# Softmax normalisation on GpSimd: both query tiles of an attention step in one multiply, with the `s_pn` counts and the `stack_k_lo` waits reset to match

A Trainium2 kernel in raw Bass, reviewed for correctness before it was run.

## The reference

~~~python
import math
import jax, jax.numpy as jnp
from jax import lax
import numpy as np
D_MODEL = 1024
BATCH = 1
SEQ = 1024
DEPTH = 2
N_MIXERS = 2
N_CONV = (DEPTH + 1) // 2
N_ATTN = DEPTH // 2
CONV_WIDTH = 3
HEAD_DIM = 64
N_HEADS = D_MODEL // HEAD_DIM
Q_BLOCK = 128
RMS_EPS = 1e-6
kernel_name = "hybrid_shortconv_forgetting_attention"
def _rmsnorm(x, g):
    xf = x.astype(jnp.float32)
    inv = lax.rsqrt(jnp.mean(xf * xf, axis=-1, keepdims=True) + RMS_EPS)
    return (xf * inv * g.astype(jnp.float32)).astype(x.dtype)
def _short_conv_layer(x, norm_g, w_in, conv_w, w_out):
    h = _rmsnorm(x, norm_g)
    proj = jnp.einsum('bsd,de->bse', h, w_in)
    b_g, c_g, xin, z = jnp.split(proj, 4, axis=-1)
    u = c_g * xin
    y = lax.conv_general_dilated(
        u, conv_w[:, None, :].astype(u.dtype),
        window_strides=(1,), padding=[(CONV_WIDTH - 1, 0)],
        dimension_numbers=('NWC', 'WIO', 'NWC'),
        feature_group_count=D_MODEL)
    y = b_g * y * jax.nn.silu(z)
    return x + jnp.einsum('bse,ed->bsd', y, w_out)
def _forgetting_attention(q, k, v, log_f):
    S = q.shape[2]
    c = jnp.cumsum(log_f, axis=-1)
    scale = 1.0 / math.sqrt(HEAD_DIM)
    kpos = jnp.arange(S)
    neg = jnp.finfo(jnp.float32).min
    def block(i):
        start = i * Q_BLOCK
        qb = lax.dynamic_slice_in_dim(q, start, Q_BLOCK, axis=2)
        cb = lax.dynamic_slice_in_dim(c, start, Q_BLOCK, axis=2)
        s = jnp.einsum('bhqd,bhkd->bhqk', qb, k) * scale
        s = s + cb[..., :, None] - c[..., None, :]
        qpos = start + jnp.arange(Q_BLOCK)
        s = jnp.where(kpos[None, :] <= qpos[:, None], s, neg)
        p = jax.nn.softmax(s, axis=-1)
        return jnp.einsum('bhqk,bhkd->bhqd', p, v)
    out = lax.map(block, jnp.arange(S // Q_BLOCK))
    nb, b, h, qn, dh = out.shape
    return jnp.transpose(out, (1, 2, 0, 3, 4)).reshape(b, h, nb * qn, dh)
def _attn_layer(x, norm_g, w_in, b_f, q_g, k_g, w_out):
    B, S, D = x.shape
    h = _rmsnorm(x, norm_g)
    proj = jnp.einsum('bsd,de->bse', h, w_in)
    q = proj[..., 0 * D:1 * D]
    k = proj[..., 1 * D:2 * D]
    v = proj[..., 2 * D:3 * D]
    z = proj[..., 3 * D:4 * D]
    f_logit = proj[..., 4 * D:].astype(jnp.float32) + b_f.astype(jnp.float32)
    to_heads = lambda t: jnp.transpose(t.reshape(B, S, N_HEADS, HEAD_DIM), (0, 2, 1, 3))
    q = _rmsnorm(to_heads(q), q_g).astype(jnp.float32)
    k = _rmsnorm(to_heads(k), k_g).astype(jnp.float32)
    v = to_heads(v).astype(jnp.float32)
    log_f = jnp.transpose(jax.nn.log_sigmoid(f_logit), (0, 2, 1))
    o = _forgetting_attention(q, k, v, log_f)
    o = jnp.transpose(o, (0, 2, 1, 3)).reshape(B, S, D).astype(x.dtype)
    o = o * jax.nn.silu(z)
    return x + jnp.einsum('bse,ed->bsd', o, w_out)
def setup_inputs(seed: int = 0) -> dict:
    key = jax.random.key(seed)
    ks = jax.random.split(key, 12)
    D = D_MODEL
    s_d = D ** -0.5
    x = jax.random.normal(ks[0], (BATCH, SEQ, D), jnp.float32)
    conv_norm_g = 1.0 + 0.02 * jax.random.normal(ks[1], (N_CONV, D), jnp.float32)
    conv_w_in = jax.random.normal(ks[2], (N_CONV, D, 4 * D), jnp.float32) * s_d
    conv_w = jax.random.normal(ks[3], (N_CONV, CONV_WIDTH, D), jnp.float32) * (CONV_WIDTH ** -0.5)
    conv_w_out = jax.random.normal(ks[4], (N_CONV, D, D), jnp.float32) * s_d
    attn_norm_g = 1.0 + 0.02 * jax.random.normal(ks[5], (N_ATTN, D), jnp.float32)
    attn_w_in = jax.random.normal(ks[6], (N_ATTN, D, 4 * D + N_HEADS), jnp.float32) * s_d
    attn_b_f = jax.random.uniform(ks[7], (N_ATTN, N_HEADS), jnp.float32, 1.0, 4.0)
    attn_q_norm_g = 1.0 + 0.02 * jax.random.normal(ks[8], (N_ATTN, HEAD_DIM), jnp.float32)
    attn_k_norm_g = 1.0 + 0.02 * jax.random.normal(ks[9], (N_ATTN, HEAD_DIM), jnp.float32)
    attn_w_out = jax.random.normal(ks[10], (N_ATTN, D, D), jnp.float32) * s_d
    return {"x": x, "conv_norm_g": conv_norm_g, "conv_w_in": conv_w_in, "conv_w": conv_w,
            "conv_w_out": conv_w_out, "attn_norm_g": attn_norm_g, "attn_w_in": attn_w_in,
            "attn_b_f": attn_b_f, "attn_q_norm_g": attn_q_norm_g, "attn_k_norm_g": attn_k_norm_g,
            "attn_w_out": attn_w_out}
def reference(x, conv_norm_g, conv_w_in, conv_w, conv_w_out, attn_norm_g, attn_w_in,
              attn_b_f, attn_q_norm_g, attn_k_norm_g, attn_w_out):
    for i in range(DEPTH):
        j = i // N_MIXERS
        if i % N_MIXERS == 0:
            x = _short_conv_layer(x, conv_norm_g[j], conv_w_in[j], conv_w[j], conv_w_out[j])
        else:
            x = _attn_layer(x, attn_norm_g[j], attn_w_in[j], attn_b_f[j],
                            attn_q_norm_g[j], attn_k_norm_g[j], attn_w_out[j])
    return x
_drawn_inputs = setup_inputs
def setup_inputs(seed=0):
    import zlib
    import numpy as np
    out = dict(_drawn_inputs(seed))
    spreads = {}
    factors = {'attn_norm_g': 7.692, 'attn_q_norm_g': 8.0, 'attn_k_norm_g': 8.0}
    for name, (base, spread) in spreads.items():
        noise = np.random.default_rng([zlib.crc32(name.encode()), seed]).standard_normal(out[name].shape)
        drawn = base * np.exp(spread * noise) if base else spread * noise
        out[name] = __import__('jax').numpy.asarray(drawn.astype(out[name].dtype))
    for name, factor in factors.items():
        out[name] = (out[name] * factor).astype(out[name].dtype)
    return out
~~~

## The kernel before

This version passed the check below.

Parts that the change does not touch are left out, as marked.

~~~python
import concourse.bass as bass
from concourse import mybir
from contextlib import ExitStack
F32 = mybir.dt.float32
F32R = mybir.dt.float32r
BF16 = mybir.dt.bfloat16
ALU = mybir.AluOpType
ACT = mybir.ActivationFunctionType
AX = mybir.AxisListType
P = 128
D = 1024
S = 1024
KT = D // P
NH = 16
DH = D // NH
PAIRS = NH // 2
HALF = S // 2
TAPS = 3
EPS = 1e-6
MASKED = -3.0e38
N_CIN, N_COUT, N_FORGET, N_AIN, N_AOUT = 0, 4 * KT, 5 * KT, 5 * KT + 1, 9 * KT + 1
N_TILES = 10 * KT + 1
CONV_COLUMNS = [1, 2, 3, 0]
ATTN_COLUMNS = [0, 1, 3, 2]
B_PROJ, B_SCORE, B_PT, B_OUT, B_MISC = 0, 2, 4, 6, 7
STEPS = [(x, t) for x in range(2) for t in (3, 2, 1, 0)]
CHUNK0 = [0, 4, 7, 9, 10, 14, 17, 19]
CHUNKS = 20
AHEAD = 4
def counted(value):
    return not isinstance(value, int) or value > 0
def hybrid(nc, x, w_cin, w_cout, w_ain, w_forget, w_aout, conv_gain, conv_taps, attn_gain, b_forget,
           q_gain, k_gain, out):
    x1_dram = nc.dram_tensor("x1_dram", [P, KT, S], F32, kind="Internal").ap()
    c_dram = nc.dram_tensor("c_dram", [NH, 4, S], F32, kind="Internal").ap()
    with ExitStack() as ctx:
        def sb(name, shape, dt=F32, where=ctx):
            return where.enter_context(nc.sbuf_tensor(name, shape, dt))
        def sem(name):
            return ctx.enter_context(nc.semaphore(name))
        ps = ctx.enter_context(nc.psum_tensor("ps", [P, 8, HALF], F32))
# ... lines 42 to 57 left out
        osum = sb("osum", [P, HALF])
        p_small = sb("p_small", [P, 2, 3 * P * 2])
        v_ctx = ExitStack()
        v_t = sb("v_t", [P, S], where=v_ctx)
# ... lines 62 to 81 left out
        denom = sb("denom", [P, 4])
        rdenom = sb("rdenom", [P, 4])
        acc = scr[:, 0:S]
        sq2 = scr[:, S:2 * S]
# ... lines 86 to 101 left out
        v_st = sb("v_st", [P, 2, KT, P], F32R)
        p_big = sb("p_big", [P, 2, S])
        pt_hi = sb("pt_hi", [P, 2, HALF], F32R)
        pt_lo = sb("pt_lo", [P, 2, HALF], F32R)
# ... lines 106 to 152 left out
        s_exp = sem("exp_done")
        s_rd = sem("denominators_inverted")
        s_pn = sem("p_normalised")
        s_ptr = sem("p_transposed")
        s_pth = sem("pt_hi_made")
# ... lines 158 to 304 left out
        def _(pe):
# ... lines 306 to 391 left out
            def transpose_p(it, i, c):
# ... lines 393 to 395 left out
                if c == 0:
                    pe.wait_ge(s_pn, 16 * pair + 2 * i + 2)
                if counted(CHUNKS * pair + g - 1):
                    pe.wait_ge(s_ptl, CHUNKS * pair + g - 1)
                src = p_big if i % 2 == 0 else p_small
                for kp in range(2):
                    for par in range(2):
# ... lines 403 to 555 left out
        def _(act):
            A = nc.scalar.activation
# ... lines 558 to 622 left out
            def forget(part):
                f = p_big[0:NH, 0, :]
                if part == 0:
                    act.wait_ge(s_f, 4)
# ... lines 627 to 639 left out
            def softmax_exp(it, i, par):
                pair = it - 1
                t = STEPS[i][1]
                w = 2 * P * (t + 1)
                col = 2 * (i % 2) + par
                act.wait_ge(s_max, 16 * pair + 2 * i + par + 1)
                if counted(CHUNKS * pair + (CHUNK0[i - 1] if i else 0) - (1 if i == 0 else 0)):
                    act.wait_ge(s_ptr, CHUNKS * pair + (CHUNK0[i - 1] if i else 0) - (1 if i == 0 else 0))
                if counted(16 * pair + 2 * i + par - 3):
                    act.wait_ge(s_rd, 16 * pair + 2 * i + par - 3)
                dst = (p_big if i % 2 == 0 else p_small)[:, par, 0:w]
                if t >= 2:
                    src = ps[:, B_SCORE:B_SCORE + 2, 0:w // 2]
                    dst = dst.rearrange("p (b n) -> p b n", b=2)
                else:
                    src = ps[:, B_SCORE + par, 0:w]
                A(dst, src, ACT.Exp, bias=neg_max[:, col:col + 1],
                  accum_out=denom[:, col:col + 1]).then_inc(s_exp, 1)
            def pt_split(it, g):
                pair = it - 1
# ... lines 660 to 792 left out
        def _(dve):
            v = nc.vector
            TT, TS, STT = v.tensor_tensor, v.tensor_scalar, v.scalar_tensor_tensor
# ... lines 796 to 808 left out
            for c in range(2 * KT):
                h, k = divmod(c, KT)
                dve.wait_ge(s_hh, c + 1)
                STT(h_lo[:, k, halves(h)], x_t[:, k, halves(h)], g1[:, k:k + 1],
                    h_hi[:, k, halves(h)].bitcast(F32), ALU.mult, ALU.subtract).then_inc(s_h, 1)
            dve.wait_ge(s_zero, 1)
            for k in range(KT):
# ... lines 816 to 820 left out
            dve.wait_ge(s_sq1, KT)
            own(TS(gq[:, :], gq[:, :], -0.5 / DH ** 0.5, None, ALU.mult))
            own(TS(gk[:, :], gk[:, :], -0.5, None, ALU.mult))
            def rsqrt(turn):
                for h in range(2):
# ... lines 826 to 828 left out
                t = ubuf[:, 0:S]
                own(TT(t, inv[:, :], inv[:, :], ALU.mult))
                own(STT(t, t, -0.5, mbuf, ALU.mult, ALU.mult))
                own(STT(inv[:, :], t, 1.5, inv[:, :], ALU.add, ALU.mult))
                return v.memset(ubuf[:, 0:2], 0.0).then_inc(s_inv, 1)
            rsqrt(0)
            dve.wait_ge(s_inv, 1)
            with dve.Fori(0, KT) as j:
                base = steps[0] + j * 8
                local = 0
                for t in range(4):
                    for h in range(2):
# ... lines 841 to 843 left out
                        if t == 0:
                            TT(ca[:, hs], ps[:, u, :], inv[:, hs], ALU.mult).then_inc(s_evac, 1)
                        if t == 1:
                            dve.wait_ge(s_evac, 8 * j + h + 1)
                            TT(ubuf[:, 2 + h * HALF:2 + (h + 1) * HALF], ps[:, u, :], ca[:, hs],
                               ALU.mult).then_inc(s_evac, 1)
                            dve.wait_ge(s_u, 2 * j + h + 1)
                            for i in range(TAPS):
                                w = taps[:, TAPS - 1 - i, bass.ds(j, 1)]
                                us = ubuf[:, 2 + h * HALF - i:2 + (h + 1) * HALF - i]
                                if i == 0:
                                    ins = TS(ca[:, hs], us, w, None, ALU.mult)
                                else:
                                    ins = STT(ca[:, hs], us, w, ca[:, hs], ALU.mult, ALU.add)
                                local += 1
                                ins.then_inc(s_dve, 1)
                                dve.wait_ge(s_dve, base + local)
                        if t == 2:
                            TT(gate[:, hs], ps[:, u, :], inv[:, hs], ALU.mult).then_inc(s_evac, 1)
                        if t == 3:
                            TT(yb[:, hs], ps[:, u, :], inv[:, hs], ALU.mult).then_inc(s_evac, 1)
                            dve.wait_ge(s_evac, 8 * j + u + 1)
                            local += 1
                            TT(yb[:, hs], yb[:, hs], ca[:, hs], ALU.mult).then_inc(s_dve, 1)
                            dve.wait_ge(s_dve, base + local)
                            dve.wait_ge(s_gate, 2 * j + h + 1)
                            TT(yb[:, hs], yb[:, hs], gate[:, hs], ALU.mult).then_inc(s_y, 1)
                            dve.wait_ge(s_yhi, 2 * j + h + 1)
                            TT(y_lo[:, j, hs], yb[:, hs],
# ... lines 873 to 875 left out
            with dve.Fori(0, 2) as i:
                base = steps[0] + i * 8
                for t in range(4):
                    for h in range(2):
# ... lines 880 to 885 left out
                        dve.wait_ge(s_evac, 8 * KT + 8 * i + u + 1)
                        TS(h_hi[:, m, hs], x_t[:, m, hs], gain, None, ALU.mult).then_inc(s_dve, 1)
                        dve.wait_ge(s_dve, base + u + 1)
                        STT(h_lo[:, m, hs], x_t[:, m, hs], gain, h_hi[:, m, hs].bitcast(F32),
                            ALU.mult, ALU.subtract).then_inc(s_h, 1)
            steps[0] += 16
            def set_stacks(value, rows):
# ... lines 893 to 901 left out
            def forget(part):
                f, m0, ones = p_big[0:NH, 0, :], p_big[0:NH, 1, :], y2[0:NH, KT - 1, :]
                if part == 0:
                    for h in range(2):
                        dve.wait_ge(s_unit, 2 * N_FORGET + h + 1)
                        ins = TT(f[:, halves(h)], ps[0:NH, 4 + h, :], inv[0:NH, halves(h)], ALU.mult)
                    ins.then_inc(s_f, 1)
                    dve.wait_ge(s_f, 1)
# ... lines 910 to 912 left out
                    dve.wait_ge(s_f, 3)
                    STT(f, m0, 2.0, f, ALU.mult, ALU.subtract).then_inc(s_f, 1)
                if part == 1:
                    dve.wait_ge(s_spill, 16 * KT)
# ... lines 917 to 919 left out
                    dve.wait_ge(s_f, 5)
                    v.tensor_tensor_scan(f, ones, m0, 0.0, ALU.mult, ALU.add).then_inc(s_f, 1)
                if part == 2:
                    dve.wait_ge(s_fa, 3)
# ... lines 924 to 926 left out
            def row_max(it, i, par):
                pair = it - 1
                t = STEPS[i][1]
                w = 2 * P * (t + 1)
                col = 2 * (i % 2) + par
                dve.wait_ge(s_sc, 16 * pair + 2 * i + par + 1)
                if t >= 2:
                    src, ax = ps[:, B_SCORE:B_SCORE + 2, 0:w // 2], AX.XY
                else:
                    src, ax = ps[:, B_SCORE + par, 0:w], AX.X
                v.tensor_reduce(neg_max[:, col:col + 1], src, ax, ALU.max, negate=True).then_inc(s_max, 1)
            def invert(it, i, par):
                pair = it - 1
                col = 2 * (i % 2) + par
                dve.wait_ge(s_exp, 16 * pair + 2 * i + par + 1)
                if counted(16 * pair + 2 * i + par - 3):
                    dve.wait_ge(s_pn, 16 * pair + 2 * i + par - 3)
                v.reciprocal(rdenom[:, col:col + 1], denom[:, col:col + 1]).then_inc(s_rd, 1)
            def pt_low(it, g):
                pair = it - 1
# ... lines 947 to 954 left out
            def out_gate(it, i):
# ... lines 956 to 960 left out
                dst = y2[r:r + DH, pair, halves(1 if t == 2 else 0)]
                TT(dst, osum[r:r + DH, :], dst, ALU.mult).then_inc(s_y2, 1)
            def stack_q_lo(pair, side):
                o, r = DH * side, DH * (1 - side)
                dve.wait_ge(s_qhi, 2 * pair + side + 1)
                TT(q1[r:r + DH, side, :], qn[o:o + DH, :], q1[o:o + DH, side, :].bitcast(F32),
                   ALU.subtract).then_inc(s_stq, 1)
            def v_low(pair, side):
                dve.wait_ge(s_vhi, 2 * pair + side + 1)
                TT(v_st[:, side, :, DH:P], ps[:, B_MISC, :].rearrange("p (k d) -> p k d", d=DH),
                   v_st[:, side, :, 0:DH].bitcast(F32), ALU.subtract).then_inc(s_vlo, 1)
            NEWTON = 3
            def refine(it, u, base, local):
                dst = (qn, kn)[u // 2][:, halves(u % 2)]
                dve.wait_ge(s_guess, 8 * it + 2 * u + 2)
                if counted(2 * it):
                    dve.wait_ge(s_vtr, 2 * it)
                TT(newton[:, :], y0[:, :], y0[:, :], ALU.mult).then_inc(s_dve, 1)
                dve.wait_ge(s_dve, base + local + 1)
                STT(newton[:, :], ps[:, B_MISC, :], EPS, newton[:, :], ALU.add, ALU.mult).then_inc(s_dve, 1)
                dve.wait_ge(s_dve, base + local + 2)
                STT(newton[:, :], newton[:, :], 3.0, y0[:, :], ALU.subtract, ALU.mult).then_inc(s_dve, 1)
                dve.wait_ge(s_dve, base + local + 3)
                STT(dst, dst, (gq, gk)[u // 2][:, :], newton[:, :], ALU.mult, ALU.mult).then_inc(s_qkn, 1)
                return local + NEWTON
            def qk_evac(it, u):
                dve.wait_ge(s_unit, 2 * N_AIN + 8 * it + u + 1)
                if u < 2:
                    if counted(2 * it):
                        dve.wait_ge(s_stq, 2 * it)
                else:
                    if counted(2 * it):
                        dve.wait_ge(s_khi, 2 * it)
                        dve.wait_ge(s_stk, 2 * it)
                TT((qn, kn)[u // 2][:, halves(u % 2)], ps[:, B_PROJ + u % 2, :],
                   inv[:, halves(u % 2)], ALU.mult).then_inc(s_qkraw, 1)
            def vz_evac(it, u):
                h = u % 2
                dve.wait_ge(s_unit, 2 * N_AIN + 8 * it + u + 1)
                if u >= 6:
                    if counted(2 * it):
                        dve.wait_ge(s_vtr, 2 * it)
                    dve.wait_ge(s_qkn, 4 * it + 4)
                    dst = v_t[:, halves(h)]
                else:
                    dst = y2[:, it, halves(h)]
                TT(dst, ps[:, B_PROJ + h, :], inv[:, halves(h)], ALU.mult).then_inc(s_vz, 1)
            def iteration(it, proj, att, before, base):
                local = 0
                for i in range(8):
                    own, at = (it, i - 1) if i else (it - 1, 7)
                    chunks = STEPS[at][1] + 1 if (att and i) or (before and not i) else 0
                    if att:
                        row_max(it, i, 0)
                    if att and i and STEPS[i - 1][1] in (1, 3) and (i >= 2 or before):
                        out_gate(*((it, i - 2) if i >= 2 else (it - 1, 7)))
                    if att and i == 0:
                        vz_evac(it - 1, 7)
                    if proj and 1 <= i <= 4:
                        qk_evac(it, i - 1)
                    if proj and 5 <= i:
                        vz_evac(it, i - 1)
                    if not proj and i > 4:
                        add_ahead(i - 2)
                    if att:
                        invert(it, i, 0)
                    for c in range(min(2, chunks)):
                        pt_low(own, CHUNK0[at] + c)
                    if att and i == 0:
                        v_low(it - 1, 0)
                    if not proj and i == 0:
                        y2_low(0)
                    if att:
                        row_max(it, i, 1)
                    if not proj and i == 1:
                        y2_low(4)
                    if att and proj and i == 0:
                        stack_q_lo(it - 1, 1)
                    if att and i == 1:
                        v_low(it - 1, 1)
                    for c in range(2, chunks):
                        pt_low(own, CHUNK0[at] + c)
                    if not att and i == 1:
                        dve.wait_ge(s_clear, 1)
                        set_stacks(1.0, 4)
                    if att:
                        invert(it, i, 1)
                    if proj and 2 <= i <= 5:
                        local = refine(it, i - 2, base, local)
                    if not att and i in (2, 4, 5):
                        forget((2, 4, 5).index(i))
                    if proj and i == 7:
                        stack_q_lo(it, 0)
                    if not proj and i == 0:
                        y2_low(2)
                    if not proj and i == 1:
                        stack_q_lo(it - 1, 1)
                        y2_low(6)
                    if not proj and 2 <= i <= 4:
                        add_ahead(i - 2)
                    if chunks and STEPS[at][1] % 2 == 0:
                        out_sum(own, at)
                return local
            def y2_low(k):
                dve.wait_ge(s_y2h, k + 1)
                TT(h_lo[:, k, :], y2[:, k, :], h_hi[:, k, :].bitcast(F32), ALU.subtract).then_inc(s_y2v, 1)
            def add_ahead(u):
                m, h = divmod(u, 2)
                dve.wait_ge(s_unit, 2 * N_AOUT + u + 1)
                dve.wait_ge(s_x1r[m % 2], 16 * (m // 2 + 1))
                dve.wait_ge(s_y2v, m // 2 + 1)
                if counted((m + 1) // 2):
                    dve.wait_ge(s_y2l, (m + 1) // 2)
                TT(y2[:, m, halves(h)], ps[:, B_PROJ + h, :], (qn, kn)[m % 2][:, halves(h)],
                   ALU.add).then_inc(s_pre, 1)
            first = steps[0] + iteration(0, True, False, False, steps[0])
            per = iteration(1, True, True, False, first)
            with dve.Fori(2, PAIRS) as it:
                iteration(it, True, True, True, first + (it - 1) * per)
            iteration(PAIRS, False, True, True, first + (PAIRS - 1) * per)
            add_ahead(6)
            add_ahead(7)
            pt_low(PAIRS, CHUNK0[7])
            out_sum(PAIRS, 7)
            out_gate(PAIRS, 7)
            for h in range(2):
                dve.wait_ge(s_y2h, KT + h)
                TT(h_lo[:, KT - 1, halves(h)], y2[:, KT - 1, halves(h)],
                   h_hi[:, KT - 1, halves(h)].bitcast(F32), ALU.subtract).then_inc(s_y2v, 1)
            def add_out(m, h):
                dve.wait_ge(s_unit, 2 * (N_AOUT + m) + h + 1)
                dve.wait_ge(s_x1r[m % 2], 16 * (m // 2 + 1))
                dve.wait_ge(s_y2v, KT // 2 + 2)
                bank = (B_PROJ, B_PROJ + 1, B_OUT, B_MISC)[(2 * m + h) % 4]
                TT(y2[:, m, halves(h)], ps[:, bank, :], (qn, kn)[m % 2][:, halves(h)],
                   ALU.add).then_inc(s_or, 1)
            add_out(AHEAD, 0)
            add_out(AHEAD, 1)
            for u in range(2 * AHEAD):
                m, h = divmod(u, 2)
                dve.wait_ge(s_tail, u + 1)
                dve.wait_ge(s_pre, u + 1)
                TT(y2[:, m, halves(h)], ps[:, B_SCORE + u % 4, :], y2[:, m, halves(h)],
                   ALU.add).then_inc(s_fin, 1)
            for m in range(AHEAD + 1, KT):
                for h in range(2):
                    add_out(m, h)
        @block.gpsimd
        def _(pool):
            g = nc.gpsimd
            TT = g.tensor_tensor
            g.memset(ident[:, :], 0.0).then_inc(s_ident, 1)
            pool.wait_ge(s_ident, 1)
            g.affine_select(out=ident[:, :], in_=ident[:, :], compare_op=ALU.not_equal, fill=1.0, base=0,
                            pattern=[[-1, P]], channel_multiplier=1).then_inc(s_ident, 1)
            g.memset(acc, 0.0).then_inc(s_zero, 1)
            pool.wait_ge(s_zero, 1)
            pool.wait_ge(s_vconst, 1)
            pool.wait_ge(s_ident, 2)
            g.affine_select(out=mask_bf[:, 0:P], in_=mask_bf[:, 0:P], compare_op=ALU.is_ge, fill=MASKED,
                            base=0, pattern=[[-1, P]], channel_multiplier=1)
            g.tensor_copy(ident_bf[:, :], ident[:, :]).then_inc(s_ident, 1)
            def w_low(n, slot):
                pool.wait_ge(s_whi, n + 1)
                TT(w_lo[:, slot, :, :], w_raw[:, slot, :, :], w_hi[:, slot, :, :].bitcast(F32),
                   ALU.subtract).then_inc(s_wlo, 1)
            w_low(0, 0)
            for k in range(KT):
                pool.wait_ge(s_sqm, k + 1)
                if k:
                    pool.wait_ge(s_sqa, k)
                TT(acc[:, halves(0)], acc[:, halves(0)], sq2[:, halves(k % 2)], ALU.add).then_inc(s_sqa, 1)
                if k == 1:
                    w_low(1, 1)
            def conv_block(j, first):
                for t in range(4):
                    if not first or t:
                        w_low(4 * j + t + 1, (t + 1) % 2)
                    if t == 2:
                        for h in range(2):
                            pool.wait_ge(s_evac, 8 * j + 2 + h + 1)
                            pool.wait_ge(s_inv, 1)
                            us = ubuf[:, 2 + h * HALF:2 + (h + 1) * HALF]
                            TT(us, us, inv[:, halves(h)], ALU.mult).then_inc(s_u, 1)
            conv_block(0, True)
            with pool.Fori(1, KT) as j:
                conv_block(j, False)
            pool.wait_ge(s_ylo, 2 * KT)
            g.memset(acc, 0.0).then_inc(s_zero, 1)
            pool.wait_ge(s_zero, 2)
            with pool.Fori(0, 2) as i:
                for t in range(4):
                    w_low(N_COUT + 4 * i + t + 1, (t + 1) % 2)
                    for h in range(2):
                        u = 8 * i + 2 * t + h
                        pool.wait_ge(s_sqm, 2 * KT + u + 1)
                        pool.wait_ge(s_sqa, KT + u)
                        TT(acc[:, halves(h)], acc[:, halves(h)], sq2[:, halves(h)], ALU.add)\
                            .then_inc(s_sqa, 1)
            w_low(N_AIN, 1)
            def normalise(it, i, par):
                pair = it - 1
                w = 2 * P * (STEPS[i][1] + 1)
                col = 2 * (i % 2) + par
                pool.wait_ge(s_rd, 16 * pair + 2 * i + par + 1)
                p = (p_big if i % 2 == 0 else p_small)[:, par, 0:w]
                TT(p, p, rdenom[:, col:col + 1].broadcast_to([P, w]), ALU.mult).then_inc(s_pn, 1)
            def square_lo(it, u):
                src = (qn, kn)[u // 2][:, halves(u % 2)]
                pool.wait_ge(s_qsq, 4 * it + u + 1)
                if u == 0:
                    if counted(2 * it):
                        pool.wait_ge(s_vtr, 2 * it)
                else:
                    pool.wait_ge(s_ssq, 4 * it + u)
                TT(sq_raw[:, :], src, src, ALU.mult).then_inc(s_sqp, 1)
                pool.wait_ge(s_sqp, 4 * it + u + 1)
                TT(sq_lo[:, :], sq_raw[:, :], sq_hi[:, :].bitcast(F32), ALU.subtract)\
                    .then_inc(s_sql, 1)
            def stack_k_lo(pair, side):
                r = DH * side
                pool.wait_ge(s_khi, 2 * pair + side + 1)
                TT(k2[r:r + DH, side, :], kn[r:r + DH, :], k1[r:r + DH, side, :].bitcast(F32),
                   ALU.subtract).then_inc(s_stk, 1)
                pool.wait_ge(s_stk, 2 * pair + side + 1)
            def y2_low(k):
                pool.wait_ge(s_y2h, k + 1)
                TT(h_lo[:, k, :], y2[:, k, :], h_hi[:, k, :].bitcast(F32), ALU.subtract).then_inc(s_y2l, 1)
            def iteration(it, proj, att):
                for i in range(8):
                    if proj and i % 2 == 0:
                        w_low(N_AIN + 4 * it + i // 2 + 1, (N_AIN + i // 2 + 1) % 2)
                    if not proj and i in (4, 5, 7):
                        n = N_AOUT + 2 + (4, 5, 7).index(i)
                        w_low(n, n % 2)
                    if att:
                        normalise(it, i, 0)
                    if att and i == 1 and proj:
                        pool.wait_ge(s_pn, 16 * it - 13)
                        stack_k_lo(it - 1, 1)
                    if not proj and i == 0:
                        y2_low(1)
                    if not proj and i == 2:
                        pool.wait_ge(s_pn, 16 * it - 11)
                        stack_k_lo(it - 1, 1)
                    if proj and i == 7:
                        if att:
                            pool.wait_ge(s_pn, 16 * it - 1)
                        else:
                            pool.wait_ge(s_wlo, N_AIN + 4 * it + 5)
                        stack_k_lo(it, 0)
                    if att:
                        normalise(it, i, 1)
                    if proj and 1 <= i <= 4:
                        square_lo(it, i - 1)
                    if not proj and i == 0:
                        y2_low(3)
                    if not proj and i == 1:
                        y2_low(5)
                        w_low(N_AOUT + 1, (N_AOUT + 1) % 2)
            iteration(0, True, False)
            iteration(1, True, True)
            with pool.Fori(2, PAIRS) as it:
                iteration(it, True, True)
            iteration(PAIRS, False, True)
            for n in range(N_AOUT + AHEAD + 1, N_TILES):
                w_low(n, n % 2)
def kernel(**inputs):
    import numpy as np
    import concourse.bacc as bacc
    from concourse.bass_utils import run_bass_kernel_spmd
    nc = bacc.Bacc("TRN2", target_bir_lowering=False, num_devices=1)
    def tiles(w, blocks, order):
        w = w.reshape(KT, P, blocks, KT, P).transpose(3, 2, 1, 0, 4)[:, order]
        return w.reshape(KT * blocks, P, KT, P)
    def rows(v):
        return np.moveaxis(v.reshape(*v.shape[:-1], KT, P), -1, 0)
    w_a = inputs["attn_w_in"][0]
    laid_out = {
        "x": inputs["x"][0].T.reshape(KT, P, S).transpose(1, 0, 2),
        "w_cin": tiles(inputs["conv_w_in"][0], 4, CONV_COLUMNS),
        "w_cout": tiles(inputs["conv_w_out"][0], 1, [0]),
        "w_ain": tiles(w_a[:, :4 * D], 4, ATTN_COLUMNS),
        "w_forget": w_a[:, 4 * D:].reshape(KT, P, NH).transpose(1, 0, 2),
        "w_aout": tiles(inputs["attn_w_out"][0], 1, [0]),
        "conv_gain": rows(inputs["conv_norm_g"][0]),
        "conv_taps": rows(inputs["conv_w"][0]),
        "attn_gain": rows(inputs["attn_norm_g"][0]),
        "b_forget": inputs["attn_b_f"][0].reshape(NH, 1),
        "q_gain": inputs["attn_q_norm_g"][0].reshape(DH, 1),
        "k_gain": inputs["attn_k_norm_g"][0].reshape(DH, 1),
    }
    arrays, args = {}, []
    for name, a in laid_out.items():
        a = np.ascontiguousarray(a)
        arrays[f"in_{name}"] = a
        args.append(nc.dram_tensor(f"in_{name}", a.shape, mybir.dt.from_np(a.dtype), kind="ExternalInput").ap())
    args.append(nc.dram_tensor("out", (P, KT, S), F32, kind="ExternalOutput").ap())
    hybrid(nc, *args)
    result = run_bass_kernel_spmd(nc, [arrays], core_ids=[0])
    return result.results[0]["out"].transpose(2, 1, 0).reshape(1, S, D)
~~~

## The change

Each attention step has two query tiles, and GpSimd multiplied each tile's exponentials by its inverse row sum in a separate instruction. The change handles both tiles in one `tensor_tensor` over `[P, 2, w]`, broadcasting the two adjacent `rdenom` columns along the keys. `s_pn` rises by 2 per instruction, so waits in other engines keep their numbers. The Pool waits in front of `stack_k_lo` move back to the last completed normalisation.

~~~diff
--- before.py
+++ after.py
@@ -1157,15 +1157,15 @@
                         pool.wait_ge(s_sqa, KT + u)
                         TT(acc[:, halves(h)], acc[:, halves(h)], sq2[:, halves(h)], ALU.add)\
                             .then_inc(s_sqa, 1)
             w_low(N_AIN, 1)
-            def normalise(it, i, par):
+            def normalise(it, i):
                 pair = it - 1
                 w = 2 * P * (STEPS[i][1] + 1)
-                col = 2 * (i % 2) + par
-                pool.wait_ge(s_rd, 16 * pair + 2 * i + par + 1)
-                p = (p_big if i % 2 == 0 else p_small)[:, par, 0:w]
-                TT(p, p, rdenom[:, col:col + 1].broadcast_to([P, w]), ALU.mult).then_inc(s_pn, 1)
+                col = 2 * (i % 2)
+                pool.wait_ge(s_rd, 16 * pair + 2 * i + 2)
+                p = (p_big if i % 2 == 0 else p_small)[:, :, 0:w]
+                TT(p, p, rdenom[:, col:col + 2].unsqueeze(2).broadcast_to([P, 2, w]), ALU.mult).then_inc(s_pn, 2)
             def square_lo(it, u):
                 src = (qn, kn)[u // 2][:, halves(u % 2)]
                 pool.wait_ge(s_qsq, 4 * it + u + 1)
                 if u == 0:
@@ -1192,26 +1192,24 @@
                         w_low(N_AIN + 4 * it + i // 2 + 1, (N_AIN + i // 2 + 1) % 2)
                     if not proj and i in (4, 5, 7):
                         n = N_AOUT + 2 + (4, 5, 7).index(i)
                         w_low(n, n % 2)
-                    if att:
-                        normalise(it, i, 0)
                     if att and i == 1 and proj:
-                        pool.wait_ge(s_pn, 16 * it - 13)
+                        pool.wait_ge(s_pn, 16 * it - 14)
                         stack_k_lo(it - 1, 1)
                     if not proj and i == 0:
                         y2_low(1)
                     if not proj and i == 2:
-                        pool.wait_ge(s_pn, 16 * it - 11)
+                        pool.wait_ge(s_pn, 16 * it - 12)
                         stack_k_lo(it - 1, 1)
                     if proj and i == 7:
                         if att:
-                            pool.wait_ge(s_pn, 16 * it - 1)
+                            pool.wait_ge(s_pn, 16 * it - 2)
                         else:
                             pool.wait_ge(s_wlo, N_AIN + 4 * it + 5)
                         stack_k_lo(it, 0)
                     if att:
-                        normalise(it, i, 1)
+                        normalise(it, i)
                     if proj and 1 <= i <= 4:
                         square_lo(it, i - 1)
                     if not proj and i == 0:
                         y2_low(3)
~~~

## The check

The check is the build for the chip, then a run in the instruction-level simulator with its race detector on. The run must end, and the outputs must be finite and agree with the reference within bounds. The ways it can end:

A. it passes
B. a data race: two accesses to the same memory (SBUF, PSUM or DRAM) that nothing orders, a PSUM bank conflict among them
C. a semaphore race: a wait that different increments can meet, or an increment or clear that is not ordered with a wait and can change what the wait sees
D. deadlock or hang: instructions wait on each other for ever, whether the build finds the cycle, the simulator stops, or the run times out
E. NaN or inf turns up in an output or on the way
F. wrong values: finite, but they differ from the reference by more than the check allows
G. a read of memory that was never written or still holds another tile's data, or an access out of bounds
H. the build refuses the kernel: no space, an operand or instruction that the hardware rules do not allow, or a check of the builder such as low-precision accumulation
I. the chip stops the program with an error

## The review, before the run

**Counts on `s_pn`.** Let B = 16 * pair.
- The merged `normalise(it, i)` takes the semaphore from B+2i to B+2i+2. Eight steps give 16 per iteration, as before.
- PE's `transpose_p` waits for `16 * pair + 2 * i + 2`, which is exactly the new value. It always needed both tiles.
- DVE's `invert` waits for B+2i-3 (par 0) or B+2i-2 (par 1). Step i-2 moves the count from B+2i-4 to B+2i-2, so that one increment meets both waits. The odd target is skipped over, but the wait is `ge` and only Pool increments.
- At i = 0 and 1 the same arithmetic lands on steps 6 and 7 of the previous pair.

**Pool's waits on itself.** Each must be reachable before the normalise that now follows it.
- i = 1: after `normalise(it, 0)` the count is 16(it-1)+2 = 16it-14. This matches.
- i = 7: after step 6 it is 16(it-1)+14 = 16it-2. This matches.
- Last iteration, i = 2: after step 1 it is 16(it-1)+4 = 16it-12. This matches.

Keeping the old constants would have hung Pool.

**Deadlock.**
- The merged instruction waits for `s_rd` at B+2i+2. Between the two inverts of a step, DVE runs `row_max` for par 1 and work on earlier chunks. The visible code there asks for no result of the current normalise.
- ACT's exponential waits on `s_max`, on transposes through step i-2 and on `s_rd` of step i-2. None needs the current normalise.
- `stack_k_lo` and the last iteration's `y2_low(1)` now precede the whole normalise. They already preceded its second half, which the transposes required, so no new cycle follows.

**Buffers.**
- `p_big` and `p_small`: both tiles are written by ACT before their `s_exp` counts. DVE's inverts wait on those and Pool waits on both inverts. Reuse is held by ACT's `s_ptr` wait through step i-2.
- `rdenom`: columns `col` and `col + 1` are both written before the `s_rd` wait passes. The overwrite two steps later is held by the `s_pn` wait above.
- `k2` side 1 at i = 1: the old readers are PE's scores of the previous pair. Pool has passed `s_rd` of `(it, 0, 1)`, which goes back through `s_exp`, `s_max` and `s_sc` to later PE work.
- `k2` side 0 at i = 7: step 6 is normalised, so the scores of steps 0 to 3 are finished.
- `h_lo[:, 1, :]`: `y2_low(1)` loses the earlier `s_rd` wait of `normalise(it, 0, 0)`. It still waits for `s_y2h` at 2, behind ACT's write of `h_hi`. The same projection reads both arrays, so ACT must already be ordered after it. ACT's wait is not shown.

**Missing fence.** At i = 2 of the last iteration the preceding Pool instruction is now `w_low(N_AOUT + 1, ...)`, and the `s_pn` wait does not cover it. The Trainium skill (GPSIMD Engine Reference) says consecutive Pool instructions are no barrier between cores. Here `w_low` touches the weight buffers, while `stack_k_lo` touches `k2`, `kn` and `k1`, so no bytes are shared.

**Shapes and numerics.**
- w is 1024 or 512 in `p_big` (width 1024), and 768 or 256 in `p_small` (width 768). Both tiles of a step have the same w.
- `unsqueeze(2).broadcast_to([P, 2, w])` gives one factor per tile and zero step along keys, so the products match the old ones. All operands are 3-D fp32 in SBUF, and none is in PSUM.

**Least trust.** `.then_inc(s_pn, 2)` on a compute instruction. The Trainium skill's overview says compute semaphores increment by 1, and no visible compute line uses another step. If the builder enforces that, it refuses here. The page does not show such a check, and `then_inc` takes a value. `unsqueeze` is a lesser doubt of the same kind.

Chances: A 75%, B 5%, C 4%, D 4%, E 0.5%, F 2%, G 0.5%, H 8%, I 1%.

Forecast: A.

## The result

The version failed with a data race.

~~~text
RaceCondition: Serialization hazard (Pool instruction with Q7 core 4 reading SBUF partitions 64-79 then Pool instruction with Q7 core 0 reading SBUF partitions 64-79): the earlier instruction is Pool instruction #266 and engine Pool is only synchronized with Pool instructions through #265 when the current instruction issues; two Q7 cores both reading, or both writing, the same 16 SBUF partitions at the same time can corrupt data and hang the Pool engine (seen on trn2 hardware). Make the Pool engine wait for the earlier instruction's completion before it issues the current one.
Earlier instruction:
I-6352 :  PL TensorTensor wait:S[w_hi_made]>=75 out=[dt.float32r@w_lo_set:[[2048, 128], [1, 1024]]] in=[dt.float32@w_raw_set:[[2048, 128], [1, 1024]], dt.float32@w_hi_set:[[2048, 128], [1, 1024]]] op=AluOpType.subtract  update:S[w_lo_made]++1
Current instruction:
I-6355 :  PL TensorTensor wait:S[stack_k_hi_made]>=16 out=[dt.float32r@k2_set+132096:[[2048, 64], [1, 1024]]] in=[dt.float32@kn_set+65536:[[1024, 64], [1, 1024]], dt.float32@k1_set+132096:[[2048, 64], [1, 1024]]] op=AluOpType.subtract  update:S[stack_k_lo_made]++1
~~~

## The repair

A later version passed the same check. Against the failing version:

~~~diff
--- before.py
+++ after.py
@@ -1193,19 +1193,19 @@
                     if not proj and i in (4, 5, 7):
                         n = N_AOUT + 2 + (4, 5, 7).index(i)
                         w_low(n, n % 2)
                     if att and i == 1 and proj:
                         pool.wait_ge(s_pn, 16 * it - 14)
                         stack_k_lo(it - 1, 1)
                     if not proj and i == 0:
                         y2_low(1)
                     if not proj and i == 2:
-                        pool.wait_ge(s_pn, 16 * it - 12)
+                        pool.wait_ge(s_wlo, N_AOUT + 2)
                         stack_k_lo(it - 1, 1)
                     if proj and i == 7:
                         if att:
                             pool.wait_ge(s_pn, 16 * it - 2)
                         else:
                             pool.wait_ge(s_wlo, N_AIN + 4 * it + 5)
                         stack_k_lo(it, 0)
                     if att:
                         normalise(it, i)
~~~

## Why

**Which instructions.** The earlier one waits for `w_hi_made` at 75. `w_low(n, slot)` waits for `n + 1`, so n = 74, which is `N_AOUT + 1` (73 + 1). Its slot is 74 % 2 = 0, and the printed output starts at offset 0. This is the `w_low(N_AOUT + 1, ...)` at i = 1 of `iteration(PAIRS, False, True)`.

The current one waits for `stack_k_hi_made` at 16. That is 2 * 7 + 1 + 1, so it is `stack_k_lo(it - 1, 1)` with it = 8, at i = 2. With `r = DH * side` = 64 it works on partitions 64 to 127. The offset 132096 is 64 * 2048 + 1024, which is partition 64, side 1.

**The order on Pool.** After the change the last iteration runs `normalise(8, 1)`, `y2_low(5)`, `w_low(74, 0)`, the wait `pool.wait_ge(s_pn, 16 * it - 12)`, then `stack_k_lo(7, 1)`. The wait's target is 116. `normalise(8, 1)` brings `s_pn` to 16 * 7 + 4 = 116, so the wait proves nothing about the `w_low` that follows it.

**Why that is a hazard.** `w_low` covers 128 partitions, and in it core 4 reads 64 to 79. The message shows that in the 64-partition instruction core 0 reads those same partitions. Core 0 can finish its share of `w_low` and begin `stack_k_lo` while core 4 is still reading. The operands are different tensors. The checker objects to two cores both reading one block of 16 partitions.

**Why the version before passed.** There `normalise(it, i, 0)` of step 2 stood between `w_low` and the wait. The target 16 * it - 11 = 117 was that instruction's own count, so the wait covered the Pool instruction directly in front of `stack_k_lo`. The merge moved this normalise behind `stack_k_lo`. The new constant then fell back past `y2_low(5)` and `w_low`.

The other two changed waits still name the direct predecessor. At i = 1 the target 16 * it - 14 is `normalise(it, 0)`. At i = 7 the target 16 * it - 2 is `normalise(it, 6)`. No Pool instruction is issued in between in either case.

**The repair.** It changes one wait, to `pool.wait_ge(s_wlo, N_AOUT + 2)`. Pool issues `w_low` for n = 0 to 74 once each up to this point, so `s_wlo` reaches 75 exactly when `w_low(74, 0)` has completed. Only then is `stack_k_lo` issued. The old `s_pn` wait is not missed, because each core works through earlier Pool instructions first. This orders the two instructions, so it is a cure and not only a silenced check. It adds no deadlock, since the producer stands earlier on the same engine. The fence behind the instruction, `pool.wait_ge(s_stk, 2 * pair + side + 1)`, was in place throughout.

The merged normalise, its `then_inc(s_pn, 2)` and its `unsqueeze(2)` broadcast are unchanged in the passing version, so the check accepts the instruction as such. Its part in the fault is its new place behind `stack_k_lo`.

**Not settled.** The message calls Pool synchronised through #265. If #266 is this `w_low`, #265 should be `y2_low(5)`, which the `s_pn` wait does not cover either. Which chain orders it is not shown. The explanation does not need it.

## On a chip

Possibly: the tool message says that two Q7 cores reading the same 16 partitions at once can corrupt data and hang the Pool engine, and that this was seen on trn2 hardware. The Trainium skill (GPSIMD Engine Reference) supports that a core may start the next Pool instruction before the others finish, but it does not state the hazard of two reads. Whether the two shares would overlap in this kernel on a chip was not run.

## The review in hindsight

The review found the place and let it go. Under "Missing fence" it wrote that "the `s_pn` wait does not cover it", then closed the doubt with "so no bytes are shared". It assumed that Pool instructions need a fence only where one touches bytes of the other.

The code spoke against that. In the first iteration the `else` branch has `pool.wait_ge(s_wlo, N_AIN + 4 * it + 5)` in front of `stack_k_lo(it, 0)`. With it = 0 that is 46, the count made by `w_low(45, ...)` at i = 6, the Pool instruction directly before. So the old kernel fenced `w_low` then `stack_k_lo` there too, on side 0, although they share no bytes there either. All the old waits on Pool's own semaphores before `stack_k_lo` named the direct predecessor, which points to a rule about the engine.

The earlier section on "Pool's waits on itself" asked only whether each target was "reachable". For a fence the second question is whether the target covers the last instruction issued. For i = 2 that answer was no, and B was still given 5%.

The counts on `s_pn`, the buffers and the merged operand shapes were judged rightly.

## What to carry to other kernels

When Pool instructions are moved or merged, list them in issue order again and check that every wait of Pool on its own semaphore in front of an instruction that starts at a different partition covers the last instruction before it. A target that can be reached may still be too low. Pool instructions that start at different partitions can put two Q7 cores on the same 16 partitions, and the checker refuses that where both are reading, or both writing, even when they share no bytes, unless a wait or an explicit drain stands between them so that Pool knows the first complete. A wait that data flow does not explain may guard such a rule, so find what it protects before giving it a new constant.
